# One layer step: memory attention, indexed sparse attention, state-space scan, gated output

A Trainium2 kernel in Tile, and a series of changes to it. Each change is traced through the code, then its result is given.

Every weight strip is loaded by DMA and split by ScalarE and VectorE into a high and a low float32r part; TensorE then sums three partial products per strip in PSUM: `strip` uses a tile of tag `ps`, `mk_rows` tiles of tag `sd`, and `mv_block` either tag. The list `jobs` fixes the order of the strips and hooks, and `run()` calls `step()` after each weight job. The list `queue` holds generators for the side work (norms, attention heads, index selection, scan), which draw PSUM tiles of tag `sd`. Long-lived activations sit in the pool `big`, whose tags have one slot each and are taken over by later stages. The framework derives the semaphores from the traced reads and writes; `drain()`, `need` and `mark` fix the order in which side work is traced.

## The inputs

The reference program's inputs, by name, type and shape:

~~~text
x_prompt: float32 [1, 256, 2048]
x_sample: float32 [1, 32, 2048]
mem_prompt: float32 [1, 256, 2048]
cache_attn_k: float32 [1, 1, 128, 2, 128]
cache_attn_v: float32 [1, 1, 128, 2, 128]
cache_idx_k: float32 [1, 1, 128, 64]
state_conv: float32 [1, 1, 3, 3072]
state_ssm: float32 [1, 1, 32, 64, 128]
cache_mem_k: float32 [1, 1, 256, 4, 256]
cache_mem_v: float32 [1, 1, 256, 4, 256]
norm_in: float32 [1, 2048]
w_in: float32 [1, 2048, 17008]
conv_w: float32 [1, 4, 3072]
conv_b: float32 [1, 3072]
dt_bias: float32 [1, 32]
a_log: float32 [1, 32]
d_skip: float32 [1, 32]
ssm_norm: float32 [1, 2048]
norm_mem: float32 [1, 2048]
w_mem_kv: float32 [1, 2048, 2048]
w_pa: float32 [1, 1024, 2048]
w_pb: float32 [1, 2048, 2048]
w_pm: float32 [1, 1024, 2048]
w_o: float32 [1, 2048, 2048]
norm_final: float32 [2048]
~~~

## The kernel

This version passes the check below. Parts that the changes do not touch are left out, as marked.

~~~python
from contextlib import ExitStack
import concourse.bass as bass
import concourse.tile as tile
from concourse import mybir
from concourse._compat import with_exitstack
F32 = mybir.dt.float32
F32R = mybir.dt.float32r
AF = mybir.ActivationFunctionType
OP = mybir.AluOpType
AX = mybir.AxisListType
P = 128
TP = 256
TS = 32
T = TP + TS
EPS = 1e-6
NEG = -1e30
NOADM = -3e38
SENT = -3.4e38
FMAX = 3.4028234663852886e38
COLS = ((0, 128, 128), (128, 256, 128), (256, 288, 32))
N_MQ, N_IQ, N_AK, N_AV, N_AQ, N_MZ, N_XBC, N_G = 8, 8, 2, 2, 8, 8, 24, 16
class Names:
    pass
@with_exitstack
def step_kernel(ctx, tc, ins, outs):
    nc = tc.nc
    V, S, G, PE = nc.vector, nc.scalar, nc.gpsimd, nc.tensor
    PS = bass.MemoryType.PSUM
    const = ctx.enter_context(tc.tile_pool(name="const", bufs=1))
    wpool = ctx.enter_context(tc.tile_pool(name="wpool", bufs=3))
    big = ctx.enter_context(tc.tile_pool(name="big", bufs=1))
    tmp = ctx.enter_context(tc.tile_pool(name="tmp", bufs=6))
    evp = ctx.enter_context(tc.tile_pool(name="evp", bufs=4))
    stp = ctx.enter_context(tc.tile_pool(name="stp", bufs=12))
    psum = ctx.enter_context(tc.tile_pool(name="psum", bufs=3, space=PS))
    dram = ctx.enter_context(tc.tile_pool(name="dram", bufs=1, space=bass.MemoryType.DRAM))
    ctx.enter_context(tc.manual_schedule())
    def ps():
        return psum.tile([P, 512], F32, tag="ps", bufs=3, name="ps")
    def sd():
        return psum.tile([P, 512], F32, tag="sd", bufs=5, name="sd")
    def t2(n=512):
        return tmp.tile([P, n], F32, tag="t2", name="t2")
    def ev(n=T):
        return evp.tile([P, n], F32, tag="ev", name="ev")
    def st(n=8):
        return stp.tile([P, n], F32, tag="st", name="st")
    SHIFT = {"A": 160, "B": 32, "E": 224, "F": 32}
    def slot(tag, shape, dt=F32):
        o = SHIFT.get(tag, 0) // 4
        n = {"E": 2304, "F": 2304, "G": 2304, "H": 2304}.get(tag, 4608)
        t = big.tile([P, n + o], dt, tag=tag, name=tag)
        m = 1
        for d in shape[1:]:
            m *= d
        t = t[:, o:o + m]
        return t if len(shape) == 2 else t.rearrange("p (a b) -> p a b", a=shape[1])
    def mm(out, lhsT, rhs, start=True, stop=True):
        PE.matmul(out, lhsT, rhs, start=start, stop=stop)
    N = Names()
# ... lines 61 to 64 left out
    def high():
        return const.tile([P, 4616], F32R, name="xh", tag="xh")[:, 0:4608].rearrange("p (k t) -> p k t", k=16)
    xh = high()
    xl = const.tile([P, 16, T], F32R, name="xl", tag="xl")
    X = (xh, xl)
    S.preload_act_table_set("natural_log_exp_and_others")
    g_mem = const.tile([P, 16], F32, name="g_mem")
    S.dma_start(g_mem, ins["cols"][:, 0:16])
    nc.sync.dma_start(N.memraw[:, 0:1], ins["memT"][:, 0:1])
    cols = const.tile([P, 288], F32, name="cols")
# ... lines 75 to 78 left out
    eps = const.tile([P, 1], F32, name="eps")
    V.memset(eps, EPS)
    ones = const.tile([P, P], F32, name="ones")
    G.memset(ones, 1.0)
    ident = const.tile([P, P], F32, name="ident")
# ... lines 84 to 88 left out
    tri = const.tile([P, P], F32, name="tri")
    G.affine_select(tri, ones, pattern=[[1, P]], compare_op=OP.is_ge, fill=0.0, base=0,
                    channel_multiplier=-1)
    def rsqrt(v, p, n, size):
        r, u = t2(n), t2(n)
        S.activation(r, p, AF.Ln, scale=1.0 / size, bias=eps)
        V.tensor_scalar(v, p, 1.0 / size, EPS, OP.mult, OP.add)
        S.activation(r, r, AF.Exp, scale=-0.5)
        V.scalar_tensor_tensor(u, r, -0.5, r, OP.mult, OP.mult)
        V.tensor_tensor(u, u, v, OP.mult)
        V.scalar_tensor_tensor(v, u, 1.5, r, OP.add, OP.mult)
    def sumsq(acc, src, first, eng=G):
        if first:
            eng.tensor_tensor(acc, src, src, OP.mult)
        else:
            q = ev(acc.shape[1])
            eng.tensor_tensor(q, src, src, OP.mult)
            eng.tensor_tensor(acc, acc, q, OP.add)
    def split_hi(dst, k, src):
        S.activation(dst[0][:, k], src, AF.Copy)
    def split_lo(dst, k, src):
        V.tensor_tensor(dst[1][:, k], src, dst[0][:, k].bitcast(F32), OP.subtract)
# ... lines 111 to 113 left out
    EVEN_ODD = (0, 2, 4, 6, 1, 3, 5, 7)
    def strip(halves, mov, evac, n=T):
        box = {}
        for j, ap in enumerate(halves):
            def go(wh, wl, j=j):
                hi, lo = getattr(N, mov) if isinstance(mov, str) else mov
                if j == 0:
                    box["p"] = ps()
                p = box["p"][:, 0:n]
                k0 = 8 * j
                last = j == len(halves) - 1
                if n == 256:
                    for w, m in ((wh, hi), (wh, lo), (wl, hi)):
                        for i in range(8):
                            mm(p, w[:, i, 0], m[:, k0 + i], j == 0 and w is wh and m is hi and i == 0,
                               last and w is wl and i == 7)
                    if last:
                        evac(p)
                    return
                for i in EVEN_ODD:
                    mm(p, wh[:, i % 2, i // 2], hi[:, k0 + i], j == 0 and i == 0, False)
                    mm(p, wh[:, i % 2, i // 2], lo[:, k0 + i], False, False)
                for i in EVEN_ODD[::-1]:
                    mm(p, wl[:, i % 2, i // 2], hi[:, k0 + i], False, last and i == 0)
                if last:
                    evac(p)
            if n == 256:
                jobs.append((ap.rearrange("p k (o c) -> p k o c", o=1), [P, 8, 1, P], go))
            else:
                jobs.append((ap, [P, 8, P], go))
    def mv_block(c, evac, get):
        box = {}
        for j in range(8):
            def go(wh, wl, j=j):
                if j == 0:
                    box["p"] = [get(), get()]
                for w in (wh, wl):
                    for i in range(2):
                        k = 2 * j + i
                        for m in range(2):
                            p = box["p"][m]
                            a = slice(m * P, m * P + P)
                            mm(p, N.memh[:, k, a], w[:, i], k == 0 and w is wh, k == 15 and w is wl)
                            if w is wh:
                                mm(p, N.meml[:, k, a], w[:, i], False, False)
                if j == 7:
                    evac(box["p"])
            jobs.append((ins["w_mv"][c, j], [P, 2, 512], go))
    def hook(f):
        jobs.append((None, None, f))
    def convert():
        i = state["c"]
        if i >= len(jobs):
            return
        state["c"] += 1
        ap, shape, go = jobs[i]
        if ap is None:
            if shape == "now":
                go()
            else:
                conv.append((None, None, go))
            return convert()
        raw = wpool.tile(shape, F32, tag="wr", name="wr")
        nc.sync.dma_start(raw, ap)
        wh = wpool.tile([P, 1088], F32R, tag="wh", name="wh")
        wl = wpool.tile([P, 1088], F32R, tag="wl", name="wl")
        if shape == [P, 8, P]:
            wh, wl = (bass.AP(tensor=w.tensor, offset=w.offset, ap=[w.ap[0], [544, 2], [P, 4], [1, P]])
                      for w in (wh, wl))
            raw = raw.rearrange("p (k e) c -> p e k c", e=2)
        elif len(shape) == 3:
            wh, wl = (w[:, 0:shape[1] * shape[2]].rearrange("p (a b) -> p a b", b=shape[2]) for w in (wh, wl))
        else:
            wh, wl = (w[:, 0:shape[1] * shape[2] * shape[3]].rearrange("p (a b c) -> p a b c", a=shape[1], b=shape[2])
                      for w in (wh, wl))
        S.activation(wh, raw, AF.Copy)
        V.tensor_tensor(wl, raw, wh.bitcast(F32), OP.subtract)
        conv.append((wh, wl, go))
    queue, active = [], []
    width = {"n": 2}
    def side(*gens):
        queue.extend(gens)
    chains = []
    clock = {"t": 0}
    def turn(key, gap):
        while clock["t"] < clock.get(key, 0):
            yield
        clock[key] = clock["t"] + gap
    def later(*fs):
        chains.append(list(fs))
# ... lines 204 to 224 left out
    def mark(n):
        done[n] = done.get(n, 0) + 1
    def need(n, k=1):
        while done.get(n, 0) < k:
            yield
    def drain():
        while queue or active or chains:
            step()
    def run():
        while conv:
            wh, wl, go = conv.pop(0)
            if wh is None:
                go()
                continue
            convert()
            go(wh, wl)
            step()
    N.mkT = slot("E", [P, 8, 256])
    N.mv = slot("F", [P, 2, 1024])
    N.mr = evp.tile([P, 258], F32, tag="ya", bufs=2, name="mr")
    N.xr = evp.tile([P, T], F32, tag="ya", bufs=2, name="xr")
    def mem_load(k0, n, eng=None):
        (eng or nc.sync).dma_start(N.memraw[:, k0:k0 + n], ins["memT"][:, k0:k0 + n])
    def mem_split(k0, n):
        for k in range(k0, k0 + n):
            g = g_mem[:, k:k + 1]
            S.activation(N.memh[:, k], N.memraw[:, k], AF.Copy, scale=g)
            V.scalar_tensor_tensor(N.meml[:, k], N.memraw[:, k], g, N.memh[:, k].bitcast(F32),
                                   OP.mult, OP.subtract)
    def mem_squares():
        yield 2
        N.macc = t2()
        for i in range(8):
            m = N.memraw[:, 2 * i:2 * i + 2].rearrange("p k t -> p (k t)")
            q = N.macc if i == 0 else t2()
            S.activation(q, m, AF.Square)
            if i:
                V.tensor_tensor(N.macc, N.macc, q, OP.add)
            yield
        V.tensor_tensor(N.macc[:, 0:256], N.macc[:, 0:256], N.macc[:, 256:512], OP.add)
        mark("macc")
    def mem_rstd():
        assert done["macc"]
        p = sd()
        mm(p[:, 0:256], ones, N.macc[:, 0:256])
        for m in range(2):
            mm(p[:, 256 + m:257 + m], N.macc[:, m * P:m * P + P], ones[:, 0:1])
        rsqrt(N.mr, p[:, 0:258], 258, 2048)
    def ev_mk(s):
        def f(p):
            if s < 6:
                S.activation(N.mkT[:, s], p, AF.Copy)
                if s == 5:
                    mem_rstd()
                return
            if s == 6:
                for a in (0, 3):
                    V.tensor_tensor(N.mkT[:, a:a + 3], N.mkT[:, a:a + 3],
                                    N.mr[:, None, 0:256].to_broadcast([P, 3, 256]), OP.mult)
            V.tensor_tensor(N.mkT[:, s], p, N.mr[:, 0:256], OP.mult)
            if s == 7:
                G.dma_start(outs["mem_k"], N.mkT)
        return f
    def mk_rows(k0, nk, box):
        def go(wh, wl):
            if k0 == 0:
                box["p"] = [sd()[:, 0:256] for _ in range(4)]
            for n, (w, m) in enumerate(((wh, N.memh), (wh, N.meml), (wl, N.memh))):
                for i in range(nk):
                    for s in range(4):
                        mm(box["p"][s], w[:, i, P * s:P * s + P], m[:, k0 + i], k0 == 0 and n == 0 and i == 0,
                           k0 + nk == 16 and n == 2 and i == nk - 1)
            if k0 + nk == 16:
                for s in range(4):
                    ev_mk(s)(box["p"][s])
        jobs.append((ins["w_mk0"][k0:k0 + nk].rearrange("k p c -> p k c"), [P, nk, 512], go))
    def ev_mv(c):
        def f(pp):
            for m in range(2):
                S.activation(N.mv[:, m, 512 * c:512 * c + 512], pp[m], AF.Copy, scale=N.mr[:, 256 + m:257 + m])
            G.dma_start(outs["mem_v"][:, :, 512 * c:512 * c + 512], N.mv[:, :, 512 * c:512 * c + 512])
        return f
    def x_load(k):
        nc.sync.dma_start(N.x[:, k:k + 2], ins["xT"][:, k:k + 2])
    def x_norm():
        yield 10
        acc = ev()
        for k in range(16):
            q = acc if k == 0 else ev()
            S.activation(q, N.x[:, k], AF.Square)
            if k:
                V.tensor_tensor(acc, acc, q, OP.add)
            if k % 3 == 2:
                yield
# ... lines 319 to 321 left out
        yield
        rsqrt(N.xr, p[:, 0:T], T, 2048)
        yield
        for k in range(16):
            V.scalar_tensor_tensor(N.x[:, k], N.x[:, k], g_in[:, k:k + 1], N.xr, OP.mult, OP.mult)
            later(lambda k=k: split_hi(X, k, N.x[:, k]), lambda k=k: split_lo(X, k, N.x[:, k]))
            yield
        mark("x")
    ROWS = ((0, 1), (1, 1), (2, 2), (4, 2), (6, 2), (8, 2), (10, 2), (12, 2), (14, 2))
    box, small = {}, []
    for k0, nk in ROWS:
        if k0 >= 4:
            jobs.append((None, "now", lambda k0=k0, nk=nk: (mem_load(k0, nk), mem_split(k0, nk))))
        mk_rows(k0, nk, box)
    jobs.append((None, "now", lambda: small[0]()))
    for s in range(4, 8):
        for h in range(2):
            jobs.append((None, "now", lambda k=4 * s + 2 * h - 16: x_load(k)))
        strip([ins["w_mk"][s - 4, h] for h in range(2)], (N.memh, N.meml), ev_mk(s), 256)
    for c in range(2):
        mv_block(c, ev_mv(c), (ps, sd)[c])
    mem_split(0, 1)
    convert()
    mem_load(1, 1)
    mem_split(1, 1)
    convert()
    mem_load(2, 2)
    mem_split(2, 2)
    convert()
    dts = const.tile([P, 64], F32, name="dts")
    dtb, alog = dts[:, 0:32], dts[:, 32:64]
    def small_loads():
        nc.sync.dma_start(cols[:, 16:272], ins["cols"][:, 16:272])
        nc.sync.dma_start(dts, bass.AP(tensor=ins["dts"].tensor, offset=ins["dts"].offset, ap=[[0, P], [1, 64]]))
    small.append(small_loads)
    sel = const.tile([P, P], F32, name="sel")
    side(mem_squares(), x_norm())
    wi = {"s": 0}
    def proj(n_, evac):
        for j in range(n_):
            s = wi["s"]
            wi["s"] += 1
            strip([ins["w_in"][s, h] for h in range(2)], X, lambda p, j=j: evac(j, p))
    off = {"o": 0}
    def cut(w, d=None):
        o = off["o"]
        off["o"] += w
        a = N.am[:, o:o + w]
        return a if d is None else a.rearrange("p (a b) -> p a b", a=d)
    def begin_x():
        drain()
        assert done["x"]
        for c in range(1, 4):
            V.tensor_tensor(sel[:, 0:32], ident[:, 0:32] if c == 1 else sel[:, 0:32],
                            ident[:, 32 * c:32 * c + 32], OP.add)
        for c in range(1, 4):
            V.tensor_copy(sel[:, 32 * c:32 * c + 32], sel[:, 0:32])
        N.mqT = slot("G", [P, 8, T])
        cmem = slot("A", [P, 16, 256])
        G.dma_start(cmem[:, 0:8], ins["cache_mem_k"])
        G.dma_start(cmem[:, 8:16], ins["cache_mem_v"])
        N.cmk = cmem[:, 0:8]
        N.cmv = cmem[:, 8:16].rearrange("p (m a) c -> p m (a c)", m=2)
        N.am = slot("C", [P, 4608])
        N.IK, N.aKT, N.KS = cut(416), cut(2 * T, 2), cut(320, 2)
        N.aVT, N.VP, N.Vc, N.Vn = cut(2 * T, 2), cut(512, 2), cut(256), cut(256)
        N.acc, N.work, N.bias = cut(544), cut(544), cut(544)
        G.dma_start(N.IK[0:64, 256:384], ins["cache_idx_k"])
        G.dma_start(N.IK[64:128, 256:384], ins["cache_idx_k"])
        G.dma_start(N.KS[:, :, 0:128], ins["cache_attn_k"])
        G.dma_start(N.Vc, ins["cache_attn_v"])
    hook(begin_x)
    proj(N_MQ, lambda j, p: S.activation(N.mqT[:, j], p, AF.Copy))
    def softmax(p, c, width_, scale):
        m = st()
        V.tensor_reduce(m[:, 0:c], p.rearrange("p (i k) -> p i k", i=c), AX.X, OP.max, negate=True)
        V.tensor_scalar(m[:, 2:2 + c], m[:, 0:c], scale, None, OP.mult)
        e = t2()[:, 0:c * width_]
        for i in range(c):
            a = slice(i * width_, (i + 1) * width_)
            S.activation(e[:, a], p[:, a], AF.Exp, scale=scale, bias=m[:, 2 + i:3 + i],
                         accum_out=m[:, 4 + i:5 + i])
        V.reciprocal(m[:, 6:6 + c], m[:, 4:4 + c])
        for i in range(c):
            a = slice(i * width_, (i + 1) * width_)
            V.tensor_scalar(e[:, a], e[:, a], m[:, 6 + i:7 + i], None, OP.mult)
        return e
    def m_head(h):
        p = sd()
        for i in range(2):
            for e in range(2):
                mm(p[:, i * 256:i * 256 + 256], N.mqT[:, 2 * h + e, i * P:i * P + P], N.mkT[:, 2 * h + e],
                   e == 0, e == 1)
        yield
# ... lines 416 to 466 left out
    def begin_m():
        N.OTm = slot("H", [P, 8, T])
        N.mi = t2(3 * P)
        side(*[m_head(h) for h in range(4)], m_sample())
    hook(begin_m)
    wt = const.tile([P, 3, 64], F32, name="wt")
    ws = const.tile([P, 4], F32, name="ws")
    def misc(j, p):
        S.activation(N.IK[0:64, 0:TP], p[0:64, 0:TP], AF.Copy)
        S.activation(N.IK[0:64, 384:416], p[0:64, TP:T], AF.Copy)
        S.activation(N.mi[64:128, 0:TP], p[64:128, 0:TP], AF.Copy)
        S.activation(N.mi[64:128, TP:TP + P].rearrange("p (a b) -> p a b", a=4),
                     p[64:128, None, TP:T].to_broadcast([64, 4, 32]), AF.Copy)
        G.dma_start(N.IK[64:128, 0:TP], N.IK[0:64, 0:TP])
        G.dma_start(N.IK[64:128, 384:416], N.IK[0:64, 384:416])
        G.dma_start(outs["idx_k"][:, 0:TP], N.IK[0:64, 0:TP])
        G.dma_start(outs["idx_k"][:, TP:T], N.IK[0:64, 384:416])
        side(g_misc())
    dt = const.tile([P, 96], F32, name="dt")
    cum = const.tile([P, 96], F32, name="cum")
    ecE = const.tile([P, 96], F32, name="ecE")
    dde = const.tile([P, 96], F32, name="dde")
    smp = const.tile([P, 3, 8], F32, name="smp")
    tri4 = const.tile([P, 32], F32, name="tri4")
    scr = dram.tile([32, T], F32, name="scr")
    def g_misc():
        yield
        p = sd()
        for i in range(3):
            PE.transpose(p[:, 64 * i:64 * i + 64], N.mi[64:128, P * i:P * i + P], ident[64:128, 64:128])
        yield
        S.activation(wt, p[:, 0:192].rearrange("p (i c) -> p i c", i=3), AF.Copy)
        yield
        u, e, z, q, a = (t2(96) for _ in range(5))
        v3 = lambda t: t.rearrange("p (i h) -> p i h", i=3)
        V.tensor_tensor(v3(u), wt[:, :, 32:64], dtb[:, None, :].to_broadcast([P, 3, 32]), OP.add)
        V.tensor_scalar(wt[:, :, 0:16], wt[:, :, 0:16], 1.0 / 32, None, OP.mult)
        for c in range(4):
            V.tensor_copy(ws[32 * c:32 * c + 32], wt[32 * c:32 * c + 32, 2, c:16:4])
        mark("misc")
        V.scalar_tensor_tensor(e, u, -1.0, u, OP.mult, OP.max)
        S.activation(e, e, AF.Exp, scale=-1.0)
        S.activation(a[:, 0:32], alog, AF.Exp)
        yield
        V.tensor_scalar(z, e, 2.0, None, OP.add)
        V.reciprocal(z, z)
        V.tensor_tensor(z, z, e, OP.mult)
        V.tensor_tensor(q, z, z, OP.mult)
        V.tensor_scalar(e, q, 1.0 / 17, None, OP.mult)
        for n in (15, 13, 11, 9, 7, 5, 3):
            V.scalar_tensor_tensor(e, e, 1.0 / n, q, OP.add, OP.mult)
        yield
        V.scalar_tensor_tensor(e, e, 1.0, z, OP.add, OP.mult)
        V.tensor_scalar(u, u, 0.0, None, OP.max)
        V.scalar_tensor_tensor(dt, e, 2.0, u, OP.mult, OP.add)
        V.scalar_tensor_tensor(v3(u), v3(dt), -1.0, a[:, None, 0:32].to_broadcast([P, 3, 32]),
                               OP.mult, OP.mult)
        yield
        p = sd()
        for i, (c0, c1, n) in enumerate(COLS):
            h = slice(32 * i, 32 * i + 32)
            for a in range(0, P, n):
                mm(p[a:a + n, h], tri[0:n, 0:n], u[0:n, h])
            mm(p[:, 96 + 32 * i:128 + 32 * i], ones[0:n], u[0:n, h])
        yield
        V.tensor_copy(cum, p[:, 0:96])
        V.tensor_tensor(dde, p[:, 96:192], cum, OP.subtract)
        S.activation(ecE, p[:, 96:192], AF.Exp)
        S.activation(dde, dde, AF.Exp)
        for j in range(4):
            a = slice(32 * j, 32 * j + 32)
            for i, t in enumerate((dt, cum, dde)):
                G.tensor_copy(smp[a, i].rearrange("p (g e) -> p g e", g=4),
                              t[a, 64:96].rearrange("p (g r) -> p g r", g=4)[:, :, 2 * j:2 * j + 2])
            G.tensor_copy(tri4[a], tri[a, a])
        yield
        p = sd()
        for i, (c0, c1, n) in enumerate(COLS):
            PE.transpose(p[0:32, c0:c1], cum[0:n, 32 * i:32 * i + 32], ident[0:n, 0:n])
        yield
        cumT = t2(T)[0:32]
        V.tensor_copy(cumT, p[0:32, 0:T])
        G.dma_start(scr, cumT)
    proj(1, misc)
    def begin_a():
        ia = slot("B", [P, 16, T])
        N.iqT, N.aqT = ia[:, 0:8], ia[:, 8:16]
    hook(begin_a)
    def score(j):
        yield from need("misc")
        ps_ = [sd(), sd()]
        for q, k in ((0, 128), (128, 256)):
            for e in range(2):
                a = slice(64 * e, 64 * e + 64)
                mm(ps_[e][:, q:q + k], N.iqT[a, j, q:q + 128], N.IK[a, 0:k])
        yield
        for e in range(2):
            h = 2 * j + e
            r = t2()[:, 0:384]
            S.activation(r, ps_[e][:, 0:384], AF.Relu)
            for i, a in enumerate((slice(0, 128), slice(128, 384))):
                w = wt[:, i, h:h + 1]
                if h == 0:
                    V.tensor_scalar(N.acc[:, a], r[:, a], w, None, OP.mult)
                else:
                    V.scalar_tensor_tensor(N.acc[:, a], r[:, a], w, N.acc[:, a], OP.mult, OP.add)
        mark("score")
    def score_sample():
        yield from need("score", 8)
        pp = []
        for b in range(2):
# ... lines 578 to 586 left out
        for b in range(2):
            r_ = t2()[:, 0:320]
            S.activation(r_, pp[b][:, 0:320], AF.Relu)
            for r in range(2):
                w = ws[:, 2 * b + r:2 * b + r + 1]
                q = r_[:, 160 * r:160 * r + 160]
                if b == 0 and r == 0:
                    V.tensor_scalar(N.work[:, 0:160], q, w, None, OP.mult)
                else:
                    V.scalar_tensor_tensor(N.work[:, 0:160], q, w, N.work[:, 0:160], OP.mult, OP.add)
        yield
        p = sd()
        mm(p[:, 0:160], sel, N.work[:, 0:160])
        yield
        V.tensor_copy(s, p[:, 0:160])
        mark("score")
    def select():
        yield from need("score", 9)
        for c in (64, 320):
            V.memset(N.acc[0:64, c:c + 64], NOADM)
        for r in range(8):
            for i, a in enumerate((slice(0, 128), slice(128, 384), slice(384, 544))):
                if i == 2 and r >= 5:
                    continue
                src = N.acc if r == 0 else N.work
                m8 = st()
                V.max(m8, src[:, a])
                V.match_replace(N.work[:, a], m8, src[:, a], SENT)
            yield
        V.tensor_scalar(N.bias, N.work, SENT, NEG, OP.not_equal, OP.mult)
        V.tensor_scalar(N.work, N.acc, -1.0, None, OP.mult)
        V.tensor_tensor(N.work, N.work, N.acc, OP.max)
        V.tensor_scalar(N.work, N.work, FMAX, NEG, OP.is_gt, OP.mult)
        V.tensor_tensor(N.bias, N.bias, N.work, OP.add)
        for c in (64, 320):
            V.memset(N.bias[0:64, c:c + 64], NEG)
        mark("select")
    def ev_iq(j, p):
        S.activation(N.iqT[:, j], p, AF.Copy)
        side(score(j))
        if j == 7:
            side(score_sample(), select())
    proj(N_IQ, ev_iq)
    def ev_ak(j, p):
        S.activation(N.aKT[:, j], p, AF.Copy)
        V.tensor_copy(N.KS[:, j, 128:160], p[:, TP:T])
        if j == 1:
            G.dma_start(outs["attn_k"], N.aKT)
    def g_av():
        yield
        p, q = sd(), sd()
        for i, (c0, c1, n) in enumerate(COLS):
            for j in range(2):
                o = p[:, 256 * i + P * j:256 * i + P * j + P] if i < 2 else q[0:32, P * j:P * j + P]
                PE.transpose(o, N.aVT[:, j, c0:c1], ident)
        yield
        S.activation(N.VP, p.rearrange("p (i c) -> p i c", i=2), AF.Copy)
        V.tensor_copy(N.Vn[0:32], q[0:32, 0:256])
        mark("select")
    def ev_av(j, p):
        S.activation(N.aVT[:, j], p, AF.Copy)
        if j == 1:
            G.dma_start(outs["attn_v"], N.aVT)
            side(g_av())
# ... lines 651 to 653 left out
    def ev_mz(j, p):
        assert done["m"] == 5
        if j == 0:
            N.ym = (slot("E", [P, 8, T], F32R), slot("F", [P, 8, T], F32R))
        g = ev()
        S.activation(g, p, AF.Silu)
        V.tensor_tensor(g, g, N.OTm[:, j], OP.mult)
        later(lambda: split_hi(N.ym, j, g), lambda: split_lo(N.ym, j, g))
        if j == 4:
            width["n"] = 4
            side(*[a_head(h) for h in range(8)], a_sample(0), a_sample(1))
    proj(N_MZ, ev_mz)
    ASC = 128 ** -0.5
    KEYS = (slice(0, 128), slice(128, 384))
# ... lines 668 to 732 left out
    cso = const.tile([P, 24, 6], F32, name="cso")
    order = list(range(4)) + list(range(16, 24)) + list(range(4, 16))
    def begin_xbc():
        N.OTa = slot("H", [P, 8, T])
        mark("OTa")
        N.xs = slot("D", [P, 16, T])
        N.bc = slot("G", [P, 8, T])
# ... lines 740 to 763 left out
    def begin_scan():
        drain()
        N.hh = slot("A", [P, 2, 2048])
        G.dma_start(N.hh[:, 1], ins["state_ssm"])
        xd = slot("B", [P, 4608])
        N.Lt = xd[:, 0:8 * T].rearrange("p (h t) -> p h t", h=8)
        N.xdt = xd[:, 8 * T:8 * T + 1536].rearrange("p (i c) -> p i c", i=3)
        N.ecB = xd[:, 8 * T + 1536:8 * T + 1536 + 640].rearrange("p (j t) -> p j t", j=4)
        N.merged = slot("C", [P, 16, T])
        width["n"] = 1
        side(*[scan(g) for g in range(4)])
    def heads(a):
        return a.rearrange("p (h c) -> p h c", h=8)
    def scan(g):
        hs = slice(512 * g, 512 * g + 512)
        Lt, xdt, ecB, hh, xs = N.Lt, N.xdt, N.ecB, N.hh, N.xs
        B_, C_ = N.bc[:, g], N.bc[:, 4 + g]
        src = scr[0:1]
        Ls, xds = Lt[:, 0:2, 256:288], xdt[:, 2, 0:P]
        def two(a):
            return a.rearrange("p (e c) -> p e c", e=2)
        def scol(i, w):
            return smp[:, i, 2 * g:2 * g + 2, None].to_broadcast([P, 2, w])
        def col(t, i, n):
            c = 32 * i + 8 * g
            return t[0:n, c:c + 8, None].to_broadcast([n, 8, 64])
        G.dma_start(Lt[:, :, 0:256], bass.AP(tensor=src.tensor, offset=src.offset + 8 * g * T,
                                             ap=[[0, P], [T, 8], [1, 256]]))
        for j in range(4):
            G.dma_start(Ls[32 * j:32 * j + 32], bass.AP(tensor=src.tensor, offset=src.offset + (8 * g + 2 * j) * T + 256,
                                                        ap=[[0, 32], [T, 2], [1, 32]]))
        for e in range(2):
# ... lines 796 to 807 left out
        yield
        cbm, bt = t2(T), t2(384)
        V.tensor_tensor(cbm[:, 0:256].rearrange("p (i t) -> p i t", i=2),
                        pc[:, 0:256].rearrange("p (i t) -> p i t", i=2),
                        tri[:, None, :].to_broadcast([P, 2, P]), OP.mult)
        V.tensor_tensor(cbm[:, 256:288], pc[:, 256:288], tri4, OP.mult)
        S.activation(bt, pb[:, 0:384], AF.Copy)
        yield
        px = []
        for i, (c0, c1, n) in enumerate(COLS):
            p = sd()
            px.append(p)
            for j in range(4):
                if n == P:
                    PE.transpose(p[:, P * j:P * j + P], xs[:, 4 * g + j, c0:c1], ident)
                else:
                    mm(p[32 * j:32 * j + 32, 0:P], xs[:, 4 * g + j, c0:c1], ident)
        yield
        def xd(i):
            if i == 2:
                V.tensor_tensor(two(xds), two(px[2][:, 0:P]), scol(0, 64), OP.mult)
            else:
                V.tensor_tensor(heads(xdt[:, i]), heads(px[i]), col(dt, i, P), OP.mult)
        def ddx(i):
            d = t2()
            if i == 2:
                G.tensor_tensor(two(d[:, 0:P]), two(xds), scol(2, 64), OP.mult)
            else:
                G.tensor_tensor(heads(d), heads(xdt[:, i]), col(dde, i, P), OP.mult)
            return d
        def decay(*rs):
            for r in rs:
                for i, (c0, c1, n) in enumerate(COLS[0:2]):
                    h = 32 * i + 8 * g + r
                    V.tensor_scalar(Lt[:, r, c0:c1], Lt[:, r, c0:c1], cum[:, h:h + 1], 0.0, OP.subtract, OP.min)
        def mask(eng, r0, r1):
            eng.tensor_tensor(Lt[:, r0:r1, 0:256], Lt[:, r0:r1, 0:256],
                              cbm[:, None, 0:256].to_broadcast([P, r1 - r0, 256]), OP.mult)
        xd(0)
        xd(1)
# ... lines 848 to 852 left out
        decay(2, 3)
        S.activation(ecB, ecB, AF.Exp)
        p = sd()
        mm(p, bt[:, 0:128], d)
        yield
        decay(4, 5)
        S.activation(Lt[:, 0:4, 0:256], Lt[:, 0:4, 0:256], AF.Exp)
        S.activation(hh[:, 0, hs], p, AF.Copy)
        yield
        decay(6, 7)
        for e in range(2):
            V.tensor_scalar(Ls[:, e], Ls[:, e], smp[:, 1, 2 * g + e:2 * g + e + 1], 0.0, OP.subtract, OP.min)
        mask(G, 0, 2)
        yield
        S.activation(Lt[:, 4:8, 0:256], Lt[:, 4:8, 0:256], AF.Exp)
        S.activation(Ls, Ls, AF.Exp)
        mask(V, 2, 4)
        yield
        mask(V, 4, 6)
        mask(G, 6, 8)
        G.tensor_tensor(Ls, Ls, cbm[:, None, 256:288].to_broadcast([P, 2, 32]), OP.mult)
        yield 2
        po = []
        def out(*js):
            for j in js:
                po.append(sd())
            for j in js:
                for i, (c0, c1, n) in enumerate(COLS[0:2]):
                    for e in range(2):
                        r = 2 * j + e
                        mm(po[j][64 * e:64 * e + 64, c0:c1], xdt[:, i, 64 * r:64 * r + 64], Lt[:, r, c0:c1])
                for w, o, c0, c1 in ((0, 288, 128, 256), (1, 416, 256, 288)):
                    for e in range(2):
                        a = P * (4 * g + j) + 64 * e
                        mm(po[j][64 * e:64 * e + 64, o:o + c1 - c0], hh[:, w, a:a + 64], C_[:, c0:c1])
            for j in js:
                for e in range(2):
                    a = slice(32 * j, 32 * j + 32)
                    mm(po[j][64 * e:64 * e + 64, 256:288], xds[a, 64 * e:64 * e + 64], Ls[a, e])
        def put(j):
            p, s = po[j], 4 * g + j
            V.scalar_tensor_tensor(xs[:, s], xs[:, s], d_col[:, s:s + 1], p[:, 0:T], OP.mult, OP.add)
            y = ev()[:, 0:160]
            V.tensor_tensor(y, p[:, 288:448], ecB[:, j], OP.mult)
            G.tensor_tensor(xs[:, s, 128:288], xs[:, s, 128:288], y, OP.add)
        out(0, 1)
        yield
# ... lines 900 to 906 left out
        p = sd()
        mm(p, bt[:, P:2 * P], ds[0])
        for i, w in ((1, 0), (2, 1)):
            G.tensor_tensor(heads(hh[:, w, hs]), heads(hh[:, w, hs]), col(ecE, i, P), OP.mult)
        yield
        V.tensor_tensor(hh[:, 0, hs], hh[:, 0, hs], p, OP.add)
        pp = [sd() for _ in range(4)]
        for j in range(4):
            a = slice(32 * j, 32 * j + 32)
            mm(pp[j][:, 0:P], bt[a, 2 * P:3 * P], ds[1][a, 0:P])
        yield
        for j in range(4):
            a = slice(512 * g + P * j, 512 * g + P * j + P)
            V.tensor_tensor(hh[:, 1, a], hh[:, 1, a], pp[j][:, 0:P], OP.add)
        G.dma_start(outs["ssm"][:, :, hs], hh[:, :, hs])
    hook(begin_scan)
    proj(N_G, lambda j, p: S.activation(N.merged[:, j], p, AF.Sigmoid))
    def ev_pm(j):
        def f(p):
            V.tensor_tensor(N.merged[:, j], N.merged[:, j], p, OP.mult)
        return f
    for j in range(16):
        strip([ins["w_pm"][j]], "ym", ev_pm(j))
    def ev_az(j, p):
        if j == 0:
            N.ya = (slot("E", [P, 8, T], F32R), slot("F", [P, 8, T], F32R))
        g = ev()
        S.activation(g, p, AF.Silu)
        V.tensor_tensor(g, g, N.OTa[:, j], OP.mult)
        later(lambda: split_hi(N.ya, j, g), lambda: split_lo(N.ya, j, g))
    proj(8, ev_az)
    def begin_y():
        drain()
        width["n"] = 2
        N.yb = (slot("A", [P, 16, T], F32R), slot("B", [P, 16, T], F32R))
    def y_norm(g, acc):
# ... lines 943 to 946 left out
        yield
        v = ev()
        rsqrt(v, p[:, 0:T], T, 512)
        yield
        for s in range(4 * g, 4 * g + 4):
# ... lines 952 to 954 left out
    def ev_bz(j, p):
        xs = N.xs
        g = ev()
        S.activation(g, p, AF.Silu)
        G.tensor_tensor(xs[:, j], xs[:, j], g, OP.mult)
        if j % 4 == 0:
            N.yacc = evp.tile([P, T], F32, tag="ya", bufs=2, name="ya")
        sumsq(N.yacc, xs[:, j], j % 4 == 0)
        if j % 4 == 3:
            side(y_norm(j // 4, N.yacc))
    hook(begin_y)
    proj(16, ev_bz)
    def ev_ga(j, p):
        if j == 0:
            N.sa = [slot("G", [P, 8, T]), slot("H", [P, 8, T])]
        S.activation(N.sa[j // 8][:, j % 8], p, AF.Sigmoid)
    proj(N_G, ev_ga)
    def ev_pa(j):
        def f(p):
            a = N.sa[j // 8][:, j % 8]
            V.tensor_tensor(a, a, p, OP.mult)
            G.tensor_tensor(N.merged[:, j], N.merged[:, j], a, OP.add)
        return f
    for j in range(16):
        strip([ins["w_pa"][j]], "ya", ev_pa(j))
    def ev_gb(j, p):
        if j == 0:
            drain()
            N.sb = slot("D", [P, 16, T])
        S.activation(N.sb[:, j], p, AF.Sigmoid)
    proj(N_G, ev_gb)
    def begin_pb():
        N.mg = (high(),
                const.tile([P, 16, T], F32R, name="mgl", tag="xl"))
    def ev_pb(j):
        def f(p):
            m = N.merged[:, j]
            V.tensor_tensor(N.sb[:, j], N.sb[:, j], p, OP.mult)
            V.tensor_tensor(m, m, N.sb[:, j], OP.add)
            if j < 15:
                later(lambda: split_hi(N.mg, j, m), lambda: split_lo(N.mg, j, m))
            else:
                split_hi(N.mg, j, m)
                split_lo(N.mg, j, m)
        return f
    hook(begin_pb)
    for j in range(16):
        strip([ins["w_pb"][j, h] for h in range(2)], "yb", ev_pb(j))
    GROUPS = ((0, 4), (4, 8), (8, 12), (12, 15), (15, 16))
    def begin_o():
        S.preload_act_table_set("natural_log_exp_and_others")
        N.x2 = slot("A", [P, 16, T])
        N.facc = evp.tile([P, T], F32, tag="ya", bufs=2, name="ya")
        N.res = [slot("G", [P, 8, T]), slot("H", [P, 8, T])]
        for i in range(2):
            G.dma_start(N.res[i], ins["xT"][:, 8 * i:8 * i + 8])
    def ev_o(j):
        def f(p):
            V.tensor_tensor(N.x2[:, j], p, N.res[j // 8][:, j % 8], OP.add)
            if j < 15:
                sumsq(N.facc, N.x2[:, j], j == 0)
                G.tensor_scalar(N.x2[:, j], N.x2[:, j], g_fin[:, j:j + 1], None, OP.mult)
                return
            q, v, x2 = ev(), ev(), N.x2
            V.tensor_tensor(q, x2[:, j], x2[:, j], OP.mult)
            S.activation(x2[:, j], x2[:, j], AF.Copy, scale=g_fin[:, j:j + 1])
            p = sd()
            mm(p[:, 0:T], ones, N.facc, True, False)
            mm(p[:, 0:T], ones, q, False, True)
            rsqrt(v, p[:, 0:T], T, 2048)
            for n, (a, b) in enumerate(GROUPS):
                V.tensor_tensor(x2[:, a:b], x2[:, a:b], v[:, None].to_broadcast([P, b - a, T]), OP.mult)
                (nc.sync if n % 2 else S).dma_start(outs["y"][:, a:b], x2[:, a:b])
        return f
    hook(begin_o)
    for j in range(16):
        strip([ins["w_o"][j, h] for h in range(2)], "mg", ev_o(j))
    run()
_COLS = {}
_o = 0
for _n, _w in (("a_q", 1024), ("a_k", 256), ("a_v", 256), ("i_q", 1024), ("i_k", 64), ("i_w", 16),
               ("a_z", 1024), ("b_z", 2048), ("b_xbc", 3072), ("b_dt", 32), ("m_q", 1024),
               ("m_z", 1024), ("g_a", 2048), ("g_b", 2048), ("g_m", 2048)):
    _COLS[_n] = (_o, _o + _w)
    _o += _w
def kernel(**inputs):
    import numpy as np
    import concourse.bacc as bacc
    from concourse.bass_utils import run_bass_kernel_spmd
    a = {n: np.ascontiguousarray(v) for n, v in inputs.items()}
    def strips(w):
        k, n = w.shape
        return w.reshape(k // 1024, 8, P, n // P, P).transpose(3, 0, 2, 1, 4)
    def chan(t):
        return t.reshape(t.shape[0], -1, P).transpose(2, 1, 0)
    def col(v):
        return v.reshape(-1, P).T
    w_in = a["w_in"][0]
    def c(n):
        return w_in[:, _COLS[n][0]:_COLS[n][1]]
# ... lines 1055 to 1082 left out
    }
    outs = {
        "y": [P, 16, T], "mem_k": [P, 8, 256], "mem_v": [P, 2, 1024], "idx_k": [64, T],
        "attn_k": [P, 2, T], "attn_v": [P, 2, T], "conv": [P, 24, 6], "ssm": [P, 2, 2048],
    }
    nc = bacc.Bacc("TRN2", target_bir_lowering=False, num_devices=1)
    arrays, ia, oa = {}, {}, {}
    for n, v in lay.items():
        v = np.ascontiguousarray(v)
        arrays["in_" + n] = v
        ia[n] = nc.dram_tensor("in_" + n, v.shape, mybir.dt.from_np(v.dtype), kind="ExternalInput").ap()
    for n, s in outs.items():
        oa[n] = nc.dram_tensor("out_" + n, s, F32, kind="ExternalOutput").ap()
    with tile.TileContext(nc) as tc:
        step_kernel(tc, ia, oa)
    r = run_bass_kernel_spmd(nc, [arrays], core_ids=[0]).results[0]
    o = {n: np.asarray(r["out_" + n]) for n in outs}
    def tok(t):
        return t.transpose(2, 1, 0).reshape(t.shape[2], -1)
# ... lines 1102 to 1106 left out
    hs = o["ssm"].transpose(1, 2, 0).reshape(2, 32, 64, P)
    mk = tok(o["mem_k"]).reshape(256, 4, 256)
    mv = o["mem_v"].transpose(1, 0, 2).reshape(256, 4, 256)
    got = (y[None, :TP], y[None, TP:], ak[None, None, :TP], av[None, None, :TP], ik[None, None, :TP],
# ... lines 1111 to 1115 left out
~~~

## The check

Each version is built for the chip and then run in the instruction-level simulator with its race detector on. The run must end, and the outputs must be finite and agree with the reference within bounds. A version can fail by a data race (a PSUM bank conflict among them), a semaphore race, a deadlock, NaN or inf, wrong values, a read of memory that it has not written, or a refusal by the build. The simulator fills memory that was never written with NaN and refuses most reads of bytes that still belong to an earlier tile. Tile gives a tile its slot at its first write; tiles of one tag take their slots in the order in which the code first writes them, while other ready work may be reordered; a deadlock over slots is found when the kernel is built.

## Change 1, to the kernel above

This one passes the check and is taken as given; some later changes start from it.

~~~diff
--- before.py
+++ after.py
@@ -272,19 +272,17 @@
         rsqrt(N.mr, p[:, 0:258], 258, 2048)
     def ev_mk(s):
         def f(p):
-            if s < 6:
-                S.activation(N.mkT[:, s], p, AF.Copy)
-                if s == 5:
-                    mem_rstd()
-                return
-            if s == 6:
-                for a in (0, 3):
-                    V.tensor_tensor(N.mkT[:, a:a + 3], N.mkT[:, a:a + 3],
-                                    N.mr[:, None, 0:256].to_broadcast([P, 3, 256]), OP.mult)
-            V.tensor_tensor(N.mkT[:, s], p, N.mr[:, 0:256], OP.mult)
-            if s == 7:
-                G.dma_start(outs["mem_k"], N.mkT)
+            S.activation(N.mkT[:, s], p, AF.Copy)
+            if s == 5:
+                mem_rstd()
         return f
+    def mk_norm():
+        yield
+        for a in range(0, 8, 2):
+            V.tensor_tensor(N.mkT[:, a:a + 2], N.mkT[:, a:a + 2],
+                            N.mr[:, None, 0:256].to_broadcast([P, 2, 256]), OP.mult)
+            yield
+        G.dma_start(outs["mem_k"], N.mkT)
     def mk_rows(k0, nk, box):
         def go(wh, wl):
             if k0 == 0:
@@ -339,7 +337,7 @@
             jobs.append((None, "now", lambda k=4 * s + 2 * h - 16: x_load(k)))
         strip([ins["w_mk"][s - 4, h] for h in range(2)], (N.memh, N.meml), ev_mk(s), 256)
     for c in range(2):
-        mv_block(c, ev_mv(c), (ps, sd)[c])
+        mv_block(c, ev_mv(c), (sd, ps)[c])
     mem_split(0, 1)
     convert()
     mem_load(1, 1)
@@ -390,6 +388,7 @@
         G.dma_start(N.IK[64:128, 256:384], ins["cache_idx_k"])
         G.dma_start(N.KS[:, :, 0:128], ins["cache_attn_k"])
         G.dma_start(N.Vc, ins["cache_attn_v"])
+        side(mk_norm())
     hook(begin_x)
     proj(N_MQ, lambda j, p: S.activation(N.mqT[:, j], p, AF.Copy))
     def softmax(p, c, width_, scale):
@@ -487,7 +486,7 @@
     ecE = const.tile([P, 96], F32, name="ecE")
     dde = const.tile([P, 96], F32, name="dde")
     smp = const.tile([P, 3, 8], F32, name="smp")
-    tri4 = const.tile([P, 32], F32, name="tri4")
+    tri4 = const.tile([P, 40], F32, name="tri4")[:, 0:32]
     scr = dram.tile([32, T], F32, name="scr")
     def g_misc():
         yield
@@ -554,6 +553,7 @@
     hook(begin_a)
     def score(j):
         yield from need("misc")
+        yield from turn("score", 1)
         ps_ = [sd(), sd()]
         for q, k in ((0, 128), (128, 256)):
             for e in range(2):
@@ -919,6 +919,7 @@
             a = slice(512 * g + P * j, 512 * g + P * j + P)
             V.tensor_tensor(hh[:, 1, a], hh[:, 1, a], pp[j][:, 0:P], OP.add)
         G.dma_start(outs["ssm"][:, :, hs], hh[:, :, hs])
+        yield
     hook(begin_scan)
     proj(N_G, lambda j, p: S.activation(N.merged[:, j], p, AF.Sigmoid))
     def ev_pm(j):
~~~

## Change 2, on top of change 1

~~~diff
--- before.py
+++ after.py
@@ -1001,9 +1001,10 @@
     hook(begin_pb)
     for j in range(16):
         strip([ins["w_pb"][j, h] for h in range(2)], "yb", ev_pb(j))
-    GROUPS = ((0, 4), (4, 8), (8, 12), (12, 15), (15, 16))
+    GROUPS = ((0, 4), (12, 14), (4, 7), (7, 10), (14, 16), (10, 12))
+    POOLED = (12, 14)
     def begin_o():
-        S.preload_act_table_set("natural_log_exp_and_others")
+        S.preload_act_table_set("abs_reciprocal_sqrt_and_small")
         N.x2 = slot("A", [P, 16, T])
         N.facc = evp.tile([P, T], F32, tag="ya", bufs=2, name="ya")
         N.res = [slot("G", [P, 8, T]), slot("H", [P, 8, T])]
@@ -1022,9 +1023,15 @@
             p = sd()
             mm(p[:, 0:T], ones, N.facc, True, False)
             mm(p[:, 0:T], ones, q, False, True)
-            rsqrt(v, p[:, 0:T], T, 2048)
+            p, pv, r = p[:, 0:T], sd()[:, 0:T], ev()
+            S.activation(r, p, AF.Abs_reciprocal_sqrt, scale=1.0 / 2048, bias=eps)
+            V.scalar_tensor_tensor(q, p, 2048 * EPS, r, OP.add, OP.mult)
+            V.scalar_tensor_tensor(q, q, -0.5 / 2048, r, OP.mult, OP.mult)
+            V.scalar_tensor_tensor(pv, q, 1.5, r, OP.add, OP.mult)
+            S.activation(v, pv, AF.Copy)
             for n, (a, b) in enumerate(GROUPS):
-                V.tensor_tensor(x2[:, a:b], x2[:, a:b], v[:, None].to_broadcast([P, b - a, T]), OP.mult)
+                e, w = (G, v) if a in POOLED else (V, pv)
+                e.tensor_tensor(x2[:, a:b], x2[:, a:b], w[:, None].to_broadcast([P, b - a, T]), OP.mult)
                 (nc.sync if n % 2 else S).dma_start(outs["y"][:, a:b], x2[:, a:b])
         return f
     hook(begin_o)
~~~

The change computes the final scale in `ev_o` from `AF.Abs_reciprocal_sqrt` with one refinement step, keeps it in PSUM as `pv` and in SBUF as `v`, and reorders `GROUPS` with two groups on GpSimd. Two things are to be checked: whether the refinement yields the same reciprocal root as `rsqrt`, and whether `GROUPS` scales each strip of `x2` once, with GpSimd reading only SBUF.

`p` holds the sum of squares, and the activation gives r ≈ (p/2048 + EPS)^-1/2. The first `scalar_tensor_tensor` forms (p + 2048·EPS)·r, the second multiplies by -0.5/2048 and by r, giving -0.5·(p/2048 + EPS)·r², and the third forms (that + 1.5)·r. This is the step that `rsqrt` applies to its own estimate. Overwriting `q` is ordered after the matmul that read it. Three `ev` tiles (`q`, `r`, `v`) fit in 4 slots, and `p` with `pv` takes 2 of 5 `sd` slots.

The six ranges of `GROUPS` have 4 + 2 + 3 + 3 + 2 + 2 = 16 strips and do not overlap. `a in POOLED` is true for the starts 12 and 14, so (12, 14) and (14, 16) both run on `G`, with `w = v`, an SBUF tile copied from `pv` by ScalarE. The Trainium skill's page "PSUM — Partial Sum Buffer" bars GpSimd from PSUM and allows VectorE one PSUM tensor input; the VectorE groups read only `pv` there. Each output DMA reads its range after the multiply that wrote it.

Verdict: it passes the check.

Result: the version passed the check.

## Change 3, on top of change 2

~~~diff
--- before.py
+++ after.py
@@ -865,12 +865,13 @@
         mask(G, 0, 2)
         yield
         S.activation(Lt[:, 4:8, 0:256], Lt[:, 4:8, 0:256], AF.Exp)
-        S.activation(Ls, Ls, AF.Exp)
+        S.activation(Lt[0:32, :, 256:288], Lt[0:32, :, 256:288], AF.Exp)
         mask(V, 2, 4)
         yield
         mask(V, 4, 6)
         mask(G, 6, 8)
-        G.tensor_tensor(Ls, Ls, cbm[:, None, 256:288].to_broadcast([P, 2, 32]), OP.mult)
+        G.tensor_tensor(Lt[0:32, :, 256:288], Lt[0:32, :, 256:288],
+                        cbm[0:32, None, 256:288].to_broadcast([32, 8, 32]), OP.mult)
         yield 2
         po = []
         def out(*js):
~~~

The change makes the `AF.Exp` and the mask multiply of the sample decay in `scan` address `Lt[0:32, :, 256:288]` instead of `Ls`. Two things are to be checked: whether every element of `Lt[0:32, :, 256:288]` has been written before the `AF.Exp` reads it, and whether every block `Ls[a, e]` that `out` multiplies has received both the exponential and the mask.

`Lt` has 8 heads of `T` = 288 columns. Its printed DMA fills `Lt[:, :, 0:256]`, and four more fill `Ls`, which is `Lt[:, 0:2, 256:288]`. `decay` and `mask` stay within columns 0:256. The new `AF.Exp` reads 8 × 32 = 256 elements on each of 32 partitions, of which heads 2 to 7, 192 elements, were never written in this tile. `xd` is `slot("B", ...)`, a tag with one slot, whose preceding printed tile is `ia` from `begin_a`. The same columns there are `N.iqT[:, 2:8, 256:288]`, filled by `ev_iq`. In `scan(0)` the activation therefore reads bytes that still belong to that earlier tile, and the simulator refuses the read.

`Ls[32 * j:32 * j + 32, e]` holds head 8g + 2j + e, and `out` multiplies all four blocks. Exponential and mask now reach partitions 0:32 only, so blocks 1 to 3, 6 of 8 heads, keep the bare clipped difference. That fault would give wrong values on a chip too, but `out` is traced after the activation, so the refused read is met first.

Verdict: it reads memory that it has not written, or goes out of bounds.

Result: the version read memory that it had not written, or went out of bounds.

~~~text
RuntimeError: Attempt to read data for sbuf tensor B_5960 (id: 694) accessed memory that's potentially conflicting with
  - B_1750 (line 52, id: 232)
~~~

## Change 4, on top of change 1

~~~diff
--- before.py
+++ after.py
@@ -1001,9 +1001,10 @@
     hook(begin_pb)
     for j in range(16):
         strip([ins["w_pb"][j, h] for h in range(2)], "yb", ev_pb(j))
-    GROUPS = ((0, 4), (4, 8), (8, 12), (12, 15), (15, 16))
+    GROUPS = ((0, 4), (12, 14), (4, 7), (7, 10), (14, 16), (10, 12))
+    POOLED = (12, 14)
     def begin_o():
-        S.preload_act_table_set("natural_log_exp_and_others")
+        S.preload_act_table_set("abs_reciprocal_sqrt_and_small")
         N.x2 = slot("A", [P, 16, T])
         N.facc = evp.tile([P, T], F32, tag="ya", bufs=2, name="ya")
         N.res = [slot("G", [P, 8, T]), slot("H", [P, 8, T])]
~~~

The change reorders and resizes `GROUPS`, defines `POOLED`, and has `begin_o` preload `abs_reciprocal_sqrt_and_small` in place of `natural_log_exp_and_others`. Two things are to be checked: whether a table set holding each function is active when `rsqrt` in `ev_o` issues `AF.Ln` and `AF.Exp`, and whether `GROUPS` covers each of the 16 strips of `x2` exactly once.

`ev_o` at `j == 15` still calls `rsqrt`, which issues `AF.Ln` and then `AF.Exp`, while `begin_o` now preloads a set named for another function. The preload does not bind later activations. Between the first printed preload and `begin_o`, the kernel already runs `AF.Silu` and `AF.Sigmoid`, and `y_norm` goes back to `rsqrt`, which contains no preload. The Trainium skill's page "ScalarE: Activation LUTs" states that a compiler pass puts a load before every activation that needs one. `AF.Ln` therefore gets its table; the cost is table switching, and the arithmetic of `rsqrt` is unchanged.

The ranges of `GROUPS`, sorted, are 0-4, 4-7, 7-10, 10-12, 12-14 and 14-16: sizes 4 + 3 + 3 + 2 + 2 + 2 = 16, with no gap or overlap. Each is multiplied once by `v` on VectorE, and its DMA reads the same `x2[:, a:b]` after that write, on ScalarE's queue for even `n` and on `nc.sync` for odd. `POOLED` is read by no printed line. All 16 strips of `y` leave scaled once.

Verdict: it passes the check.

Result: the version passed the check.
